# A change to a kernel

A Trainium2 kernel in Tile for eight cores. Each change is traced through the code before it is run; then its result is given, and at the end why.

## The inputs

From the reference program:

~~~python
D_MODEL = 1024
BATCH = 1
SEQ = 256
DEPTH = 2
HEAD_DIM = 64
Q_BLOCK = 128
GLA_HEADS = 4
GLA_DK = 64
GLA_DV = 128
GLA_GATE_RANK = 16
GLA_GATE_TAU = 16.0
GLA_CHUNK = 64
DSA_HEADS = 8
IDX_HEADS = 8
IDX_DIM = 64
DSA_TOPK_MAX = 256
FOX_HEADS = 8
FORGET_BIAS_MEAN = 2.0
DIL_HEADS = 8
DIL_PATTERNS = ((128, 1), (512, 4), (2048, 16))
REL_BUCKETS = 32
REL_MAX_DIST = 2048
REL_HEADS = 8
D_FF = 2816
N_EXPERTS = 8
TOP_K = 2
D_FF_EXPERT = 3584
ALPHA = (2 * DEPTH) ** 0.25
BETA = (8 * DEPTH) ** -0.25
LN_EPS = 1e-5
AB_SPLITS = (GLA_HEADS * GLA_DK, GLA_HEADS * GLA_DK, GLA_HEADS * GLA_DV, GLA_HEADS * GLA_DV, GLA_GATE_RANK,
             DSA_HEADS * HEAD_DIM, DSA_HEADS * HEAD_DIM, DSA_HEADS * HEAD_DIM,
             IDX_HEADS * IDX_DIM, IDX_DIM, IDX_HEADS)
CD_SPLITS = (FOX_HEADS * HEAD_DIM, FOX_HEADS * HEAD_DIM, FOX_HEADS * HEAD_DIM, FOX_HEADS,
             DIL_HEADS * HEAD_DIM, DIL_HEADS * HEAD_DIM, DIL_HEADS * HEAD_DIM)
W_AB = sum(AB_SPLITS)
def setup_float32(seed: int = 0) -> dict:
    key = jax.random.key(0)
    ks = iter(jax.random.split(key, 32))
    n_e = (DEPTH + 1) // 2
    n_o = DEPTH // 2
    def nrm(shape, scale):
        return jax.random.normal(next(ks), shape, jnp.float32) * scale
    return {
        "x": nrm((BATCH, SEQ, D_MODEL), 1.0),
        "ln_g": 1.0 + nrm((DEPTH, 2, D_MODEL), 0.02),
        "ln_b": nrm((DEPTH, 2, D_MODEL), 0.02),
        "rel_table": nrm((REL_BUCKETS, REL_HEADS), 0.2),
        "w_in_ab": nrm((n_e, D_MODEL, W_AB), D_MODEL ** -0.5),
        "w_gate_a": nrm((n_e, GLA_GATE_RANK, GLA_HEADS * GLA_DK), GLA_GATE_RANK ** -0.5),
        "b_gate_a": nrm((n_e, GLA_HEADS * GLA_DK), 0.1),
        "g_norm_a": 1.0 + nrm((n_e, GLA_DV), 0.02),
        "w_out_ab": nrm((n_e, MIX_AB, D_MODEL), MIX_AB ** -0.5 * BETA),
        "w_in_cd": nrm((n_o, D_MODEL, W_CD), D_MODEL ** -0.5),
        "b_forget": FORGET_BIAS_MEAN + nrm((n_o, FOX_HEADS), 0.1),
        "w_out_cd": nrm((n_o, MIX_CD, D_MODEL), MIX_CD ** -0.5 * BETA),
        "w1_dense": nrm((n_e, D_MODEL, D_FF), D_MODEL ** -0.5),
        "w3_dense": nrm((n_e, D_MODEL, D_FF), D_MODEL ** -0.5),
        "w2_dense": nrm((n_e, D_FF, D_MODEL), D_FF ** -0.5 * BETA),
        "w_router": nrm((n_o, D_MODEL, N_EXPERTS), D_MODEL ** -0.5),
        "w1_moe": nrm((n_o, N_EXPERTS, D_MODEL, D_FF_EXPERT), D_MODEL ** -0.5),
        "w3_moe": nrm((n_o, N_EXPERTS, D_MODEL, D_FF_EXPERT), D_MODEL ** -0.5),
        "w2_moe": nrm((n_o, N_EXPERTS, D_FF_EXPERT, D_MODEL), D_FF_EXPERT ** -0.5 * BETA),
    }
def setup_float32(seed=0):
    import zlib
    import numpy as np
    out = dict(_drawn_inputs(seed))
    spreads = {}
    factors = {'rel_table': 3.055,
     'w_gate_a': 2.686,
     'b_gate_a': 4.65,
     'g_norm_a': 22.365,
     'b_forget': 37.4}
    for name, (base, spread) in spreads.items():
        noise = np.random.default_rng([zlib.crc32(name.encode()), seed]).standard_normal(out[name].shape)
        drawn = base * np.exp(spread * noise) if base else spread * noise
        out[name] = jnp.asarray(drawn.astype(out[name].dtype))
    for name, factor in factors.items():
        out[name] = (out[name] * factor).astype(out[name].dtype)
    return out
def setup_inputs():
    return {k: jnp.asarray(v).astype(jnp.bfloat16) for k, v in setup_float32(0).items()}
~~~

## The kernel

This version passes the check below. Parts that the changes do not touch are left out, as marked.

~~~python
import itertools
import math
import numpy as np
import ml_dtypes
import concourse.bass as bass
from concourse import mybir
DBG = False
AX8 = ("core_a", "core_b", "hbm")
G8 = [list(range(8))]
BF = mybir.dt.bfloat16
F32 = mybir.dt.float32
ACT = mybir.ActivationFunctionType
OP = mybir.AluOpType
AX = mybir.AxisListType
ALPHA = 4.0 ** 0.25
EPS = 1e-5
NEG = -30000.0
ARS = "abs_reciprocal_sqrt_and_small"
def input_shard_spec():
    return {
        "rel_table": (None, AX8),
        "w_gate_a": (None, None, ("core_a", "core_b")),
# ... lines 23 to 32 left out
def rel_bucket(d):
    if d < 16:
        return d
    return min(31, 16 + int(np.float32(np.log(np.float32(d) / np.float32(16))) / np.float32(math.log(128.0)) * np.float32(16)))
def toeplitz_const():
    e = np.zeros((33, 384), np.float32)
    for j in range(384):
        d = 255 - j
        if d < 0:
            e[32, j] = NEG
        else:
            e[rel_bucket(d), j] = 1.0
    return e.astype(ml_dtypes.bfloat16)
def multiplicity_const():
    d = 128 + np.arange(128)[:, None] - np.arange(256)[None, :]
    mult = (d <= 128).astype(np.float32) + (d % 4 == 0) + (d % 16 == 0)
    v = np.where(d < 0, 0.0, np.where(mult == 0, NEG, np.log(np.maximum(mult, 1)))).astype(np.float32)
    hi = v.astype(ml_dtypes.bfloat16)
    lo = (v - hi.astype(np.float32)).astype(ml_dtypes.bfloat16)
    return np.stack([hi, lo], 1)
def kernel(tc, ins, outs):
    nc = tc.nc
    out = outs[0]
    V, S, T, GP = nc.vector, nc.scalar, nc.tensor, nc.gpsimd
    bf16 = ml_dtypes.bfloat16
    ET = mybir.EngineType
# ... lines 59 to 79 left out
    with tc.sbuf_pool(name="sb", bufs=1) as sp, tc.psum_pool(name="ps", bufs=1) as pp:
        def sb(name, shape, dt, off):
            return sp.tile(list(shape), dt, name=name, offset=off)
        def ps(name, bank, shape, dt=F32):
            return pp.tile(list(shape), dt, name=name, offset=bank * 2048)
        class Arena:
            def __init__(self, lo, hi):
                self.o, self.hi = lo, hi
            def __call__(self, name, shape, dt):
                n = 1
                for s in shape[1:]:
                    n *= s
                n *= 4 if dt == F32 else 2
                n = (n + 31) // 32 * 32
                o = self.o
                self.o += n
                assert self.o <= self.hi, (name, self.o, self.hi)
                return sb(name, shape, dt, o)
        def dump(name, t):
            if DBG:
                d = nc.dram_tensor("dbg_" + name, list(t.shape), t.dtype)
                nc.sync.dma_start(out=d[tuple(slice(None) for _ in t.shape)], in_=t)
        gate = [None]
        last = [None]
        def ld(t, src):
            i = nc.sync.dma_start(out=t, in_=src)
            if gate[0] is not None:
                tc.add_manual_dep(i.ins, gate[0].ins.name, mybir.DependencyInfo(mybir.DependencyClass.Sync, mybir.DependencyReason.DATA), reason="load behind send")
                gate[0] = None
            return i
        def kp(ap):
            return ap.rearrange("(k p) c -> p k c", p=128)
        with tc.manual_schedule(engines={ET.SP, ET.Activation, ET.PE, ET.DVE, ET.Pool}):
            BLK = 57344
            CR = 172032
# ... lines 115 to 134 left out
            for q in range(4):
                V.memset(wz[:, q * 128:q * 128 + 128], 0.0)
            V.memset(ones10, 2.0 ** -10)
            V.memset(ones7, 2.0 ** -7)
            for o, src, st, cm, base, cmp, fill in ((ident, ones_b, 1, -1, 0, OP.is_equal, 0.0), (tri_s, ones_b, 1, -1, 0, OP.is_ge, 0.0), (tris, ones_b, 1, -1, 0, OP.is_gt, 0.0),
                                                    (flip, ones_b, 1, 1, -127, OP.is_equal, 0.0), (foxm, wz[:, 0:128], -1, 1, 0, OP.is_ge, NEG)):
                GP.affine_select(out=o, in_=src, pattern=[[st, 128]], channel_multiplier=cm, base=base, compare_op=cmp, fill=fill)
            GP.iota(out=iota, pattern=[[1, 256]], base=1, channel_multiplier=0, allow_small_or_imprecise_dtypes=True)
            combr = ar("combr", [128, 2, 8], BF)
            pickr = ar("pickr", [128, 2, 8], BF)
            recv0 = ar.o
# ... lines 146 to 149 left out
            x2g = ar("x2g", [128, 2, 8, 128], BF)
            recv1 = ar.o
            wA = Arena(0, BLK)
            w1d = wA("w1d", [128, 8, 352], BF)
            w3d = wA("w3d", [128, 8, 352], BF)
            w2d = wA("w2d", [128, 3, 1024], BF)
            wo = wA("wo_ab", [128, 1024], BF)
            xs = wA("xs", [128, 2, 1024], BF)
            wqi = wA("wqi", [128, 8, 584], BF)
            wqk = wA("wqk", [128, 8, 256], BF)
            wv = wA("wv", [128, 8, 192], BF)
            wr = wA("wr", [128, 8, 80], BF)
            wo2 = wA("wo_cd", [128, 1024], BF)
            wcd = wA("wcd", [128, 8, 385], BF)
            wrow = wA("wrow", [8, 1024], BF)
            brow3 = wA("brow3", [1, 1024], BF)
            B1 = Arena(BLK + 4 * 16384, BLK + 7 * 16384 - 2048)
            Bt = Arena(BLK + 7 * 16384 - 2048, BLK + 7 * 16384)
            xoT = Bt("xoT", [128, 8, 32], BF)
            M1 = Bt("M1", [128, 256], BF)
            Lm = Bt("Lm", [128, 2, 256], BF)
            def wcols(off, n):
                return kp(wab[:, bass.ds(off, n)])
            ld(xs[:, 0], ins["x"][0, 0:128, :])
            ld(xs[:, 1], ins["x"][0, 128:256, :])
            rel = B1("rel", [33, 1], BF)
            V.memset(rel[:], 1.0)
            toe = B1("toe", [33, 384], BF)
            ld(toe[:], toe_d[:, :])
            ld(rel[0:32, :], ins["rel_table"][:, :])
            ld(wqi[:, :, 512:584], kp(wab[:, 3600:3672]))
            wg = B1("wg", [80, 64], BF)
            smallb = B1("smallb", [128, 4], BF)
            def wqi_part(q):
                ld(wqi[:, q * 2:q * 2 + 2, 0:512], kp(wab[q * 256:q * 256 + 256, 3088:3600]))
# ... lines 185 to 189 left out
            delta_s = cf[:]
            GP.dma_start(out=cf[:], in_=cf_d[:, :])
            GP.dma_start(out=wg[64:80, :], in_=ins["w_gate_a"][0])
            GP.dma_start(out=smallb[64:128, 0:1], in_=ins["b_gate_a"][0].rearrange("(p o) -> p o", o=1))
            GP.dma_start(out=smallb[0:64, 1:2], in_=ins["g_norm_a"][0].rearrange("(p o) -> p o", o=1))
            caus_s = B1("caus", [32, 256], F32)
            lnrow = B1("lnrow", [64, 128], BF)
# ... lines 197 to 206 left out
            def blk_part(i, which, q):
                ws, nm, o = (w1b, "w1", 0) if which == 1 else (w3b, "w3", 8192)
                if ws[i] is None:
                    ws[i] = sb(f"{nm}b{i}", [128, 8, 512], BF, BLK + i * 16384 + o)
                src = kp(ins[f"{nm}_moe"][0, 0][:, i * 512:(i + 1) * 512])
                k0, k1 = q
                ld(ws[i][:, k0:k1], src[:, k0:k1])
            def w2_part(i, f0, f1):
                if w2c[i] is None:
                    w2c[i] = sb(f"w2c{i}", [128, 28, 256], BF, i * 14336)
                src = kp(ins["w2_moe"][0, 0][:, i * 256:(i + 1) * 256])
                ld(w2c[i][:, f0:f1], src[:, f0:f1])
            w1s, w3s = kp(ins["w1_dense"][0]), kp(ins["w3_dense"][0])
            stream = []
            for t, src in ((w1d, w1s), (w3d, w3s)):
                for h in range(2):
                    stream.append((1.1, lambda t=t, src=src, h=h: ld(t[:, h * 4:h * 4 + 4], src[:, h * 4:h * 4 + 4])))
            for f in range(3):
                stream.append((0.8, lambda f=f: ld(w2d[0:(128, 128, 96)[f], f, :], ins["w2_dense"][0, f * 128:f * 128 + (128, 128, 96)[f], :])))
            for i, o in enumerate((0, 1544, 512, 2056, 1024, 2568)):
                if i == 2:
                    stream.append((0.05, lambda: ld(lnrow[0:32, :], ins["ln_g"].rearrange("l i (m p) -> (l i m) p", p=128))))
                if i == 3:
                    stream.append((0.05, lambda: ld(lnrow[32:64, :], ins["ln_b"].rearrange("l i (m p) -> (l i m) p", p=128))))
                    stream.append((0.4, lambda: ld(Lm[:].rearrange("p a b -> p (a b)"), mul_d[:, :])))
                stream.append((0.73, lambda i=i, o=o: ld(wcd[:, :, i * 64:(i + 1) * 64], kp(wcdi[:, bass.ds(pid * 64 + o, 64)]))))
            stream.append((0.45, lambda: ld(wcd[:, :, 384:385], kp(wcdi[:, bass.ds(pid + 1536, 1)]))))
            stream.append((0.4, lambda: ld(wo2[0:64], ins["w_out_cd"][0, bass.ds(pid * 64, 64), :])))
            stream.append((0.4, lambda: ld(wo2[64:128], ins["w_out_cd"][0, bass.ds(pid * 64 + 512, 64), :])))
            for i in range(7):
                for w in (1, 3):
                    for q, kk in enumerate(((0, 1), (1, 3), (3, 5), (5, 7), (7, 8))):
                        stream.append((0.4 * (kk[1] - kk[0]), lambda i=i, w=w, kk=kk: blk_part(i, w, kk)))
                        if (i, w, q) == (0, 1, 1):
                            stream.append((0.1, lambda: ld(wrow[:], ins["w_router"][0].rearrange("(k p) e -> k (p e)", p=128))))
                        if (i, w, q) == (1, 3, 1):
                            stream.append((0.05, lambda: ld(brow3[:], ins["ln_b"][1, 0:1, :])))
                        if (i, w, q) == (0, 1, 2):
                            stream.append((0.06, lambda: ld(bfg[:], bass.AP(tensor=ins["b_forget"], offset=0, ap=[[0, 128], [1, 1]]))))
                        if (i, w, q) == (1, 1, 1):
                            stream.append((0.06, lambda: ld(oneh[:], oneh_d[bass.ds(pid * 128, 128), :])))
            for i in range(4):
                for f0, f1 in ((0, 7), (7, 14), (14, 21), (21, 28)) if i < 3 else ((0, 7), (7, 14), (14, 21), (21, 25), (25, 28)):
                    stream.append((1.39, lambda i=i, f0=f0, f1=f1: w2_part(i, f0, f1)))
            stream.reverse()
            def win(us):
                while stream and us > 0:
                    d, f = stream.pop()
                    us -= d
                    f()
            V.memset(bias[:, 0:1], EPS)
            V.memset(bias[:, 1:2], 1.0)
            eps_b, one_b = bias[:, 0:1], bias[:, 1:2]
            def layernorm(pool, tag, halves, resid, li, own, own_b, stat_bank, split=False, pre=None, post=None, spaced=False):
                if pre:
                    S.preload_act_table_set(pre)
                z = pool(tag + "z", [128, 8, 32], F32)
                zz = pool(tag + "zz", [128, 2, 8, 32], BF)
                st = ps(tag + "st", stat_bank, [128, 2, 32])
                done = [0, 0]
                def stats(m1):
                    for m in range(done[1], m1):
                        T.matmul(out=st[:], lhsT=ones10, rhs=zz[:, :, m, :], start=(m == 0), stop=(m == 7))
                    done[1] = m1
                lag = []
                for c, y in enumerate(halves):
                    hs = slice(*PCS[c])
                    V.scalar_tensor_tensor(out=z[:, hs], in0=resid[:, hs], scalar=ALPHA, in1=y, op0=OP.mult, op1=OP.add)
                    S.activation(out=zz[:, 1, hs], in_=z[:, hs], func=ACT.Square)
                    lag.append(hs)
                    while len(lag) > (0 if spaced or c == 2 else 1):
                        h = lag.pop(0)
                        V.tensor_copy(out=zz[:, 0, h], in_=z[:, h])
                    if spaced and c:
                        stats(PCS[c - 1][1])
                if spaced:
                    warm(2, 5)
                stats(8)
                sm = pool(tag + "sm", [128, 3, 32], F32)
                V.tensor_copy(out=sm[:, 0], in_=st[:, 0])
                def bc(a):
                    return a.unsqueeze(1).to_broadcast([128, 8, 32])
                mean = sm[:, 0].unsqueeze(1).to_broadcast([128, 4, 32])
                V.tensor_tensor(out=z[:, 0:4], in0=z[:, 0:4], in1=st[:, 0].unsqueeze(1).to_broadcast([128, 4, 32]), op=OP.subtract)
                V.tensor_tensor(out=sm[:, 1], in0=sm[:, 0], in1=sm[:, 0], op=OP.mult)
                V.tensor_tensor(out=z[:, 4:8], in0=z[:, 4:8], in1=mean, op=OP.subtract)
                V.scalar_tensor_tensor(out=sm[:, 1], in0=st[:, 1], scalar=EPS, in1=sm[:, 1], op0=OP.add, op1=OP.subtract)
                S.activation(out=sm[:, 2], in_=sm[:, 1], func=ACT.Abs_reciprocal_sqrt)
                if post:
                    S.preload_act_table_set(post)
                H = (slice(0, 4), slice(4, 8))
                rstd = sm[:, 2].unsqueeze(1).to_broadcast([128, 4, 32])
                for h in H:
                    V.tensor_tensor(out=z[:, h], in0=z[:, h], in1=lngb[:, li * 8 + h.start:li * 8 + h.stop].unsqueeze(2).to_broadcast([128, 4, 32]), op=OP.mult)
                if split and own is not None:
                    zf = pool(tag + "zf", [128, 8, 32], F32)
                    for h in H:
                        V.tensor_tensor(out=zf[:, h], in0=z[:, h], in1=rstd, op=OP.mult)
                for h in H:
                    last[0] = V.tensor_tensor(out=own_b[:, h], in0=z[:, h], in1=rstd, op=OP.mult)
                if split and own is not None:
                    z = zf
                elif own is not None:
                    V.tensor_tensor(out=z[:], in0=z[:], in1=bc(sm[:, 2]), op=OP.mult)
                lb = lngb[:, 32 + li * 8:40 + li * 8].unsqueeze(2).to_broadcast([128, 8, 32])
                def add_shift():
                    V.tensor_tensor(out=own, in0=z[:], in1=lb, op=OP.add)
                return z, add_shift
            PCS = ((0, 4), (4, 6), (6, 8))
            nwarm = [0]
            def warm(n, bank):
                nwarm[0] += 1
                w = ps(f"warm{nwarm[0]}", bank, [128, 512])
                for i in range(n):
                    T.matmul(out=w[:], lhsT=wz[:, 0:128], rhs=wz[:], start=True, stop=True)
            def att_bias(tag, sbank, terms):
                sps = ps(tag + "S", sbank, [128, 384])
                for n, (l, r1, r0) in enumerate(terms):
                    T.matmul(out=sps[:, 384 - r1.shape[1]:384], lhsT=l, rhs=r1, start=(n == 0), stop=False)
                    T.matmul(out=sps[:, 0:128], lhsT=l, rhs=r0, start=False, stop=False)
                return sps
            def att_s(sps, q, k, stop=True):
                T.matmul(out=sps[:, 128:384], lhsT=q[:, 128:256], rhs=k, start=False, stop=False)
                T.matmul(out=sps[:, 0:128], lhsT=q[:, 0:128], rhs=k[:, 0:128], start=False, stop=stop)
            def att_max(pool, tag, sps, add1, add0):
                lg = pool(tag + "lg", [128, 384], F32)
                st = pool(tag + "st", [128, 8], F32)
                pb = pool(tag + "pb", [128, 384], BF)
                for j, a, b, ad in ((1, 128, 384, add1), (0, 0, 128, add0)):
                    V.tensor_tensor_reduce(out=lg[:, a:b], in0=sps[:, a:b], in1=ad, scale=-1.0, scalar=3e38, op0=OP.add, op1=OP.min, accum_out=st[:, j:j + 1])
                    S.activation(out=pb[:, a:b], in_=lg[:, a:b], func=ACT.Exp, bias=st[:, j:j + 1], scale=-1.0, accum_out=st[:, 2 + j:3 + j])
                return st, pb
            def att_norm(st, pb):
                for j, a, b in ((1, 128, 384), (0, 0, 128)):
                    V.reciprocal(out=st[:, 4 + j:5 + j], in_=st[:, 2 + j:3 + j])
                    V.tensor_scalar(out=pb[:, a:b], in0=pb[:, a:b], scalar1=st[:, 4 + j:5 + j], scalar2=None, op0=OP.mult)
                return pb
            def att_t(pool, tag, pb, tbank):
                pt = ps(tag + "PT", tbank, [128, 3, 128], BF)
                for i in (1, 2, 0):
                    T.transpose(out=pt[:, i], in_=pb[:, i * 128:(i + 1) * 128], identity=ident)
                return pt, pool(tag + "ptb", [128, 3, 128], BF)
            def att_o(ptb, v, o_ps):
                T.matmul(out=o_ps[:, 128:256], lhsT=v[0], rhs=ptb[:, 1], start=True, stop=False)
                T.matmul(out=o_ps[:, 128:256], lhsT=v[1], rhs=ptb[:, 2], start=False, stop=True)
                T.matmul(out=o_ps[:, 0:128], lhsT=v[0], rhs=ptb[:, 0], start=True, stop=True)
            def sjp(ap):
                return ap.rearrange("f (j S p) -> f S j p", j=2, S=8)
            def slot(ysend, m):
                c = [c for c in range(3) if PCS[c][0] <= m < PCS[c][1]][0]
                a, b = PCS[c]
                return c, ysend[:, a * 256:b * 256].rearrange("p (S m t) -> p S m t", S=8, m=b - a), m - a
            def evac(ysend, yps, m):
                dst = slot(ysend, m)[1][:, :, m - PCS[slot(ysend, m)[0]][0], :]
                src = yps.rearrange("p (S t) -> p S t", S=8)
                if m % 2:
                    last[0] = V.tensor_copy(out=dst, in_=src)
                else:
                    S.activation(out=dst, in_=src, func=ACT.Copy)
            def outproj(cc, sems, tag, w, oT, ysend, banks, dst):
                for m in range(8):
                    yps = ps(f"{tag}{m}", banks[m], [128, 256])[:]
                    T.matmul(out=yps, lhsT=w[:, m * 128:(m + 1) * 128], rhs=sjp(oT[:]), start=True, stop=True)
                    evac(ysend, yps, m)
                    if m in (3, 5, 7):
                        a2a(cc, sems, m // 2 - 1, dst, ysend)
            def piece(t, c):
                a, b = PCS[c]
                return t[:, a * 256:b * 256]
            def pview(t, c):
                return piece(t, c).rearrange("p (R f) -> p R f", R=8)
            def ysum(cc, sems, tag, yr, banks):
                for c in range(3):
                    cc.wait_inc(cc.sems[sems[c]], 16, acquire=[piece(yr, c)])
                    n = PCS[c][1] - PCS[c][0]
                    y = ps(f"{tag}{c}", banks[c], [128, n, 32])
                    for R in range(8):
                        T.matmul(out=y[:].rearrange("p m t -> p (m t)"), lhsT=ident, rhs=pview(yr, c)[:, R], start=(R == 0), stop=(R == 7))
                    yield y[:]
            def a2a(cc, sems, c, dst, src):
                cc.remote_dma_broadcast_einops(pview(dst, c), pview(src, c), remote_sem=cc.sems[sems[c]], rearrange="R p S f -> S p R f")
                gate[0] = last[0]
            def ag(cc, sems, dst, src):
                for h in range(2):
                    cc.remote_dma_broadcast_einops(dst[:, h], src[:, h * 4:h * 4 + 4].rearrange("p m t -> p (m t)"), remote_sem=cc.sems[sems[h]], repeat="R p f -> S p R f")
                gate[0] = last[0]
            def agrows(cc, i, dst, src):
                cc.remote_dma_broadcast_einops(dst[:], src[:], remote_sem=cc.sems[i], repeat="R (j p) f -> S (R p) j f", sizes={"j": 2})
                gate[0] = last[0]
            def rows(cc, i, tag, dst, row, banks, brow, hooks={}):
                ots = [ps(f"{tag}{q}", banks[q], [32, 256]) for q in range(4)]
                for q in range(4):
                    T.matmul(out=ots[q][:], lhsT=ones_b[0:1, 0:32], rhs=brow[0:1, q * 256:(q + 1) * 256], start=True, stop=False)
                yield
                for q in range(4):
                    for m in range(2):
                        T.matmul(out=ots[q][:, m * 128:(m + 1) * 128], lhsT=xob[:, q * 2 + m], rhs=ident, start=False, stop=(m == 1))
                n = len(dst) if isinstance(dst, list) else 2
                w = 1024 // n
                for q in range(4):
                    o, f = row[:, q * 256:(q + 1) * 256], ots[q][:]
                    if q % 2 == 0:
                        S.activation(out=o, in_=f, func=ACT.Copy)
                    else:
                        last[0] = V.tensor_copy(out=o, in_=f)
                    if q in hooks:
                        hooks[q]()
                    h, r = divmod((q + 1) * 256, w)
                    if r == 0:
                        agrows(cc, i + h - 1, dst[h - 1][:] if isinstance(dst, list) else dst[:, :, h * w - w:h * w], row[:, h * w - w:h * w])
                yield
            def token_norm(pool, tag, ysums, resid, diag, grow, brow, rbanks, sbank, wbank, col, raw=None):
                z = pool(tag + "z", [128, 8, 32], F32)
                zz = pool(tag + "zz", [128, 2, 8, 32], BF)
                st = ps(tag + "st", sbank, [1, 2, 32])
                ots = [ps(f"{tag}o{q}", rbanks[q], [32, 256]) for q in range(4)]
                def accum(c):
                    ms = range(*PCS[c])
                    for m in ms:
                        T.matmul(out=st[:], lhsT=ones10[:, 0:1], rhs=zz[:, :, m, :], start=(m == 0), stop=(m == 7))
                    for m in ms:
                        for i in range(2):
                            T.matmul(out=col[:, i:i + 1], lhsT=zz[:, i, m, :], rhs=ones10[:, 0:1], start=(raw is None and m == 0 and i == 0), stop=(m == 7 and i == 1))
                    for m in ms:
                        if raw is not None:
                            raw(z, m)
                    for m in ms:
                        T.matmul(out=ots[m // 2][:, m % 2 * 128:m % 2 * 128 + 128], lhsT=zz[:, 0, m, :], rhs=diag[:, m], start=(m % 2 == 0), stop=False)
                for c, y in enumerate(ysums):
                    hs = slice(*PCS[c])
                    V.scalar_tensor_tensor(out=z[:, hs], in0=resid[:, hs], scalar=ALPHA, in1=y, op0=OP.mult, op1=OP.add)
                    S.activation(out=zz[:, 1, hs], in_=z[:, hs], func=ACT.Square)
                    V.tensor_copy(out=zz[:, 0, hs], in_=z[:, hs])
                    if c:
                        accum(c - 1)
                yield z, zz
                accum(2)
                warm(1, wbank)
                rw = pool(tag + "rw", [1, 4, 32], F32)
                cl = pool(tag + "cl", [32, 8], F32)
                rwb = pool(tag + "rwb", [1, 2, 32], BF)
                S.activation(out=rw[:, 1], in_=st[:, 0], func=ACT.Square)
                S.activation(out=cl[:, 2:3], in_=col[:, 0:1], func=ACT.Square)
                V.tensor_tensor(out=rw[:, 1], in0=st[:, 1], in1=rw[:, 1], op=OP.min)
                V.tensor_scalar(out=rwb[:, 0], in0=st[:, 0], scalar1=-1.0, scalar2=None, op0=OP.mult)
                V.scalar_tensor_tensor(out=rw[:, 2], in0=st[:, 1], scalar=EPS, in1=rw[:, 1], op0=OP.add, op1=OP.subtract)
                V.tensor_tensor(out=cl[:, 2:3], in0=col[:, 1:2], in1=cl[:, 2:3], op=OP.min)
                V.scalar_tensor_tensor(out=cl[:, 3:4], in0=col[:, 1:2], scalar=EPS, in1=cl[:, 2:3], op0=OP.add, op1=OP.subtract)
                S.activation(out=rwb[:, 1], in_=rw[:, 2], func=ACT.Sqrt)
                S.activation(out=cl[:, 5:6], in_=cl[:, 3:4], func=ACT.Sqrt)
                V.reciprocal(out=cl[:, 4:5], in_=cl[:, 5:6])
                for i, w in enumerate((grow, brow)):
                    for q in range(4):
                        T.matmul(out=ots[q][:], lhsT=rwb[:, i], rhs=w[0:1, q * 256:(q + 1) * 256], start=False, stop=(i == 1))
                yield rw, cl, ots
            def token_rows(cc, i, dst, row, ots, rstd, hooks={}):
                n = len(dst) if isinstance(dst, list) else 2
                w = 1024 // n
                for q in range(4):
                    o = row[:, q * 256:(q + 1) * 256]
                    if q % 2 == 0:
                        S.activation(out=o, in_=ots[q][:], func=ACT.Copy, scale=rstd)
                    else:
                        last[0] = V.tensor_scalar(out=o, in0=ots[q][:], scalar1=rstd, scalar2=None, op0=OP.mult)
                    if q in hooks:
                        hooks[q]()
                    h, r = divmod((q + 1) * 256, w)
                    if r == 0:
                        agrows(cc, i + h - 1, dst[h - 1][:] if isinstance(dst, list) else dst[:, :, h * w - w:h * w], row[:, h * w - w:h * w])
            def diag_of(t, li):
                GP.tensor_tensor(out=t[:], in0=ident.unsqueeze(1).to_broadcast([128, 8, 128]), in1=lngb[:, li * 8:li * 8 + 8].unsqueeze(2).to_broadcast([128, 8, 128]), op=OP.mult)
            with tc.collective(replica_groups=G8, shared_outs=[maskr[:], o1r[:], x1g[:], y1r[:], x2g[:]], sems=11) as cc:
                warm(6, 7)
                xT = B1("xT", [128, 8, 256], BF)
                xTv = xT[:].rearrange("q k (j t) -> q k j t", j=2)
# ... lines 482 to 499 left out
                scr = nc.dram_tensor("toescr", [1, 384], BF)
# ... lines 501 to 542 left out
                def topk(a, b):
                    for r in range(a, b):
                        V.max(out=top8[:, r], in_=work[:])
                        V.match_replace(out=work[:], in_to_replace=top8[:, r], in_values=work[:], imm_value=-3e38)
# ... lines 547 to 619 left out
                def KX(i):
                    return Kx[H2, i].rearrange("p a b -> p (a b)")
# ... lines 622 to 625 left out
                def at_mm(o, l, q0):
                    T.matmul(out=o, lhsT=l, rhs=qt[H2, q0:q0 + 64], start=True, stop=True)
# ... lines 628 to 645 left out
                S.activation(out=sq[:], in_=gops[:], func=ACT.Square)
                cc.wait_inc(cc.sems[0], 16, acquire=[maskr[:]])
                T.matmul(out=dS[:, 128:384], lhsT=ident, rhs=maskr[:, 1], start=False, stop=False)
                T.matmul(out=dS[:, 0:128], lhsT=ident, rhs=maskr[:, 0, 0:128], start=False, stop=True)
# ... lines 650 to 697 left out
                def ffn_h(f):
                    n = 128 if f < 2 else 96
                    hps = [ps(f"hps{f}{i}", ((4, 5), (6, 3), (4, 5))[f][i], [128, 256]) for i in range(2)]
                    for h in range(2):
                        if f == 0:
                            cc.wait_inc(cc.sems[(3, 9)[h]], 16, acquire=[x1g[:, h]])
                        for i, w in enumerate((w1d, w3d)):
                            for k in range(h * 4, h * 4 + 4):
# ... lines 706 to 709 left out
                def ffn_y(f):
                    n = 128 if f < 2 else 96
                    for m in range(8):
                        T.matmul(out=yb[m // 2][:, m % 2], lhsT=w2d[0:n, f, m * 128:(m + 1) * 128], rhs=hT[0:n, f], start=(f == 0 and m % 2 == 0), stop=(f == 2 and m % 2 == 1))
# ... lines 714 to 755 left out
                for h in range(2):
                    cc.wait_inc(cc.sems[(6, 10)[h]], 16, acquire=[x2g[:, h]])
                    for i in range(2):
                        for k in range(h * 4, h * 4 + 4):
# ... lines 760 to 788 left out
            v2 = cA("v2", [128, 2, 128], BF)
            S.activation(out=v2[:], in_=vtr[:], func=ACT.Copy)
            odps = ps("odps", 7, [128, 256])
            ofps = ps("ofps", 5, [128, 256])
            warm(2, 6)
            dPT, dptb = att_t(cA, "dil", dP, 3)
            S.activation(out=dptb[:], in_=dPT[:], func=ACT.Copy)
            att_norm(fSt, fP)
            warm(1, 6)
            fPT, fptb = att_t(cA, "fox", fP, 2)
            V.tensor_copy(out=fptb[:], in_=fPT[:])
            att_o(dptb, [v2[:, j, 64:128] for j in range(2)], odps[64:128])
            o2T = cA("o2T", [128, 256], BF)
            S.activation(out=o2T[64:128], in_=odps[64:128], func=ACT.Copy)
            att_o(fptb, [v2[:, j, 0:64] for j in range(2)], ofps[0:64])
            S.activation(out=o2T[0:64], in_=ofps[0:64], func=ACT.Copy)
            warm(1, 6)
            o2send = Arena(recv1, 212800)("o2send", [128, 2048], BF)
            rA = Arena(recv0, recv1)
            outq = [rA(f"outq{h}", [128, 2, 256], BF) for h in range(4)]
            o2r = rA("o2r", [128, 2048], BF)
            x3r = rA("x3r", [128, 2, 1024], BF)
            y2r = rA("y2r", [128, 2048], BF)
            Xg = sb("Xg", [128, 8, 256], BF, recv0 + 4096)
            GT = rA("GT", [128, 2, 256], BF)
            with tc.collective(replica_groups=G8, shared_outs=[t[:] for t in outq] + [o2r[:], x3r[:], combr[:], pickr[:], y2r[:]], sems=14) as cc:
                outproj(cc, (0, 1, 4), "op2", wo2, o2T, o2send, (4, 0, 1, 2, 3, 7, 6, 5), o2r)
                lps = ps("lps", 0, [32, 8])
                for k in range(8):
                    T.matmul(out=lps[:], lhsT=lngb[:, 48 + k:49 + k].to_broadcast([128, 32]), rhs=wrt[:, k], start=(k == 0), stop=False)
                warm(3, 2)
                win(5.2)
                mA = Arena(recv1, 212800)
                hM = mA("hM", [128, 28, 256], BF)
                sil = mA("sil", [128, 2, 2, 256], BF)
                hA = Arena(recv1 + 4096, recv1 + 14336)
                GP.memset(sil[:], 0.0)
                x3o = x1o
                orow = hA("orow3", [32, 1024], BF)
                rt = hA("rt", [32, 32], F32)
                comb = hA("comb", [32, 8], BF)
                lsb = hA("lsb", [32, 8], F32)
                pick = hA("pick", [32, 8], BF)
                hooks = {}
                send_rows = rows(cc, 5, "otp3", x3r, orow, (7, 3, 1, 2), brow3, hooks)
                next(send_rows)
                z3, shift = layernorm(hA, "l3", ysum(cc, (0, 1, 4), "os2", o2r, (4, 6, 4)), x2o[:], 2, x3o[:], xob[:], 5, True, ARS, "silu_and_others")
                warm(4, 4)
                for k in range(8):
                    T.matmul(out=lps[:], lhsT=z3[:, k], rhs=wrt[:, k], start=False, stop=(k == 7))
                V.max(out=rt[:, 0:8], in_=lps[:])
                V.tensor_copy(out=lsb[:], in_=lps[:])
                last[0] = V.tensor_scalar(out=pick[:], in0=lsb[:], scalar1=rt[:, 1:2], scalar2=None, op0=OP.is_ge)
                agrows(cc, 2, pickr, pick)
                win(0.3)
                V.tensor_scalar(out=rt[:, 8:9], in0=rt[:, 0:1], scalar1=rt[:, 1:2], scalar2=-0.5, op0=OP.add, op1=OP.mult)
                def gates():
                    S.activation(out=rt[:, 16:24], in_=lsb[:], func=ACT.Tanh, bias=rt[:, 8:9])
                    V.tensor_scalar(out=rt[:, 24:32], in0=lsb[:], scalar1=rt[:, 1:2], scalar2=0.5, op0=OP.is_ge, op1=OP.mult)
                def send_gates():
                    V.scalar_tensor_tensor(out=comb[:], in0=rt[:, 16:24], scalar=1.0, in1=rt[:, 24:32], op0=OP.add, op1=OP.mult)
                hooks[0] = gates
                hooks[2] = send_gates
                next(send_rows)
                agrows(cc, 3, combr, comb)
                shift()
                dump("x3o", x3o[:])
                dump("comb", comb[:])
                warm(7, 4)
                win(1000.0)
                cc.wait_inc(cc.sems[2], 16, acquire=[pickr[:]])
                gt = hA("gt", [128, 2, 8], F32)
                gsel = sb("gsel", [128, 2], F32, recv1 + 16384)
                mkb = hA("mkb", [128, 2], BF)
                for j in range(2):
                    V.scalar_tensor_tensor(out=gt[:, j], in0=pickr[:, j], scalar=1.0, in1=oneh[:], op0=OP.mult, op1=OP.mult, accum_out=mkb[:, j:j + 1])
                pps = ps("pps", 5, [128, 4])
                T.matmul(out=pps[:, 2:3], lhsT=ones_b, rhs=mkb[:, 0:1], start=True, stop=False)
                T.matmul(out=pps[:, 2:3], lhsT=ones_b, rhs=mkb[:, 1:2], start=False, stop=True)
                T.matmul(out=pps[:, 0:1], lhsT=tris, rhs=mkb[:, 0:1], start=True, stop=True)
                T.matmul(out=pps[:, 1:2], lhsT=ones_b, rhs=mkb[:, 0:1], start=True, stop=False)
                T.matmul(out=pps[:, 1:2], lhsT=tris, rhs=mkb[:, 1:2], start=False, stop=True)
                warm(2, 4)
                cnt = sb("cnt", [1, 1], mybir.dt.int32, recv1 + 16384 + 32)
                V.tensor_scalar(out=cnt[:], in0=pps[0:1, 2:3], scalar1=1.0, scalar2=None, op0=OP.max)
                pos = hA("pos", [128, 2], F32)
                V.scalar_tensor_tensor(out=pos[:], in0=pps[:, 0:2], scalar=1.0, in1=mkb[:], op0=OP.add, op1=OP.mult)
                P = [sb(f"P{j}", [128, 256], BF, x2off + j * 512) for j in range(2)]
                for j in range(2):
# ... lines 878 to 891 left out
                for h in range(2):
                    cc.wait_inc(cc.sems[5 + h], 16, acquire=[x3r[:, :, h * 512:h * 512 + 512]])
                    for j in range(2):
                        for k in range(h * 4, h * 4 + 4):
                            T.matmul(out=xps[k // 2][:, k % 2].shape_from_register(rPE), lhsT=x3r[:, j, k * 128:(k + 1) * 128], rhs=P[j][:].shape_from_register(rPE), start=(j == 0 and k % 2 == 0), stop=(j == 1 and k % 2 == 1))
                for k2 in range(4):
                    o_, i_ = Xg[:, k2 * 2:k2 * 2 + 2], xps[k2][:]
                    if k2 % 2:
                        V.tensor_copy(out=o_.shape_from_register(shp["DVE"][1]), in_=i_.shape_from_register(shp["DVE"][1]))
                    else:
                        S.activation(out=o_.shape_from_register(shp["ACT"][1]), in_=i_.shape_from_register(shp["ACT"][1]), func=ACT.Copy)
                rW = T.shape_register(8)
                def filler(k):
                    nwarm[0] += 1
                    w = ps(f"warm{nwarm[0]}", 6, [128, 512])
                    for i in range(k):
                        T.matmul(out=w[:].shape_from_register(rW), lhsT=wz[:, 0:128], rhs=wz[:].shape_from_register(rW), start=True, stop=True)
                rT2, rS2, rD2 = T.shape_register(6), T.shape_register(7), V.shape_register(6)
                cc.wait_inc(cc.sems[3], 16, acquire=[combr[:]])
                for j in range(2):
                    V.scalar_tensor_tensor(out=gt[:, j], in0=combr[:, j], scalar=1.0, in1=oneh[:], op0=OP.mult, op1=OP.mult, accum_out=gsel[:, j:j + 1])
                for j in range(2):
                    V.tensor_scalar(out=P[j][:], in0=P[j][:], scalar1=gsel[:, j:j + 1], scalar2=None, op0=OP.mult)
                def back_maps():
                    gtp = ps("gtp", 3, [128, 2, 256], BF)
                    for j in range(2):
                        for st in range(2):
                            T.transpose(out=gtp[:, st, j * 128:(j + 1) * 128], in_=P[j][:, st * 128:(st + 1) * 128], identity=ident)
                    for st in range(2):
                        V.tensor_copy(out=GT[:, st].rearrange("s (S j p) -> s S j p", S=8, j=2), in_=sjp(gtp[:, st]))
                    two = (nreg["PE"] + 127) // 256
                    T.move_shape([rW], [[(1, ((328 - nreg["PE"]) // 256) * 511 + 1)]])
                    T.move_shape([rT2], [[(1, two * 127 + 1)]])
                    T.move_shape([rS2], [[(1, two * 255 + 1)]])
                    V.move_shape([rD2], [[(1, ((nreg["DVE"] + 127) // 256) * 127 + 129)]])
                for f in range(28):
                    hps = ps(f"mh{f}", 4 + f % 4, [128, 2, 256])
                    b, fo = f // 4, (f % 4) * 128
                    for i, w in enumerate((w1b[b], w3b[b])):
                        for k in range(8):
                            T.matmul(out=hps[:, i].shape_from_register(rPE), lhsT=w[:, k, fo:fo + 128], rhs=Xg[:, k].shape_from_register(rPE), start=(k == 0), stop=(k == 7))
# ... lines 933 to 936 left out
                    if f == 2:
                        back_maps()
                S.preload_act_table_set("sqrt_and_others")
                eA = Arena(BLK, BLK + 20480)
                y2s = eA("y2s", [128, 2048], BF)
                yT = eA("yT", [128, 3, 256], BF)
                GP.memset(yT[:], 0.0)
                ysd = eA("ysd", [128, 2, 2, 128], BF)
                GP.memset(ysd[:], 0.0)
                dg4 = eA("dg4", [128, 8, 128], BF)
                diag_of(dg4, 3)
                def down_y(m, fs, yps):
                    for f in fs:
                        T.matmul(out=yps[:].shape_from_register(rPE), lhsT=w2c[m // 2][:, f, (m % 2) * 128:(m % 2) * 128 + 128], rhs=hM[:, f].shape_from_register(rPE), start=(f == 0), stop=(f == 27))
                    if fs[-1] == 27:
                        S.activation(out=yT[:, m % 2 + m // 7].shape_from_register(shp["ACT"][0]), in_=yps[:].shape_from_register(shp["ACT"][0]), func=ACT.Copy)
                def down_t(m):
                    tps = ps(f"mt{m}", 2 + m % 2, [128, 2, 128], BF)
                    T.transpose(out=tps[:, 0], in_=yT[:, m % 2 + m // 7, 0:128], identity=ident)
                    T.matmul(out=tps[:, 1].shape_from_register(rT2), lhsT=yT[:, m % 2 + m // 7, 128:256], rhs=ident.shape_from_register(rT2), is_transpose=True)
                    V.tensor_copy(out=ysd[:, m % 2].rearrange("p a b -> p (a b)").shape_from_register(rD2), in_=tps[:].rearrange("p a b -> p (a b)").shape_from_register(rD2))
# ... lines 958 to 1005 left out
                for h in range(4):
                    hs = slice(h * 256, h * 256 + 256)
                    cc.wait_inc(cc.sems[9 + h], 16, acquire=[outq[h][:]])
                    nc.sync.dma_start(out=ov[:, :, hs], in_=outq[h][:])
~~~

## The check

Each version is built for the chip and then run in the instruction-level simulator with its race detector on. The run must end, and the outputs must be finite and agree with the reference within bounds. A version can fail by a data race, a semaphore race, a deadlock, NaN or inf, wrong values, a read of memory that it has not written, or a refusal by the build. The simulator fills memory that was never written with NaN and refuses most reads of bytes that still belong to an earlier tile. Tile gives a tile its slot at its first write; tiles of one tag take their slots in the order in which the code first writes them, while other ready work may be reordered; a deadlock over slots is found when the kernel is built.

## Change 1, to the kernel above

~~~diff
--- before.py
+++ after.py
@@ -163,6 +163,7 @@
             wcd = wA("wcd", [128, 8, 385], BF)
             wrow = wA("wrow", [8, 1024], BF)
             brow3 = wA("brow3", [1, 1024], BF)
+            grow3 = wA("grow3", [1, 1024], BF)
             B1 = Arena(BLK + 4 * 16384, BLK + 7 * 16384 - 2048)
             Bt = Arena(BLK + 7 * 16384 - 2048, BLK + 7 * 16384)
             xoT = Bt("xoT", [128, 8, 32], BF)
@@ -241,6 +242,8 @@
                             stream.append((0.1, lambda: ld(wrow[:], ins["w_router"][0].rearrange("(k p) e -> k (p e)", p=128))))
                         if (i, w, q) == (1, 3, 1):
                             stream.append((0.05, lambda: ld(brow3[:], ins["ln_b"][1, 0:1, :])))
+                        if (i, w, q) == (1, 3, 2):
+                            stream.append((0.05, lambda: ld(grow3[:], ins["ln_g"][1, 0:1, :])))
                         if (i, w, q) == (0, 1, 2):
                             stream.append((0.06, lambda: ld(bfg[:], bass.AP(tensor=ins["b_forget"], offset=0, ap=[[0, 128], [1, 1]]))))
                         if (i, w, q) == (1, 1, 1):
@@ -415,7 +418,7 @@
                     if r == 0:
                         agrows(cc, i + h - 1, dst[h - 1][:] if isinstance(dst, list) else dst[:, :, h * w - w:h * w], row[:, h * w - w:h * w])
                 yield
-            def token_norm(pool, tag, ysums, resid, diag, grow, brow, rbanks, sbank, wbank, col, raw=None):
+            def token_norm(pool, tag, ysums, resid, diag, grow, brow, rbanks, sbank, wbank, col, raw=None, mid=None):
                 z = pool(tag + "z", [128, 8, 32], F32)
                 zz = pool(tag + "zz", [128, 2, 8, 32], BF)
                 st = ps(tag + "st", sbank, [1, 2, 32])
@@ -423,13 +426,13 @@
                 def accum(c):
                     ms = range(*PCS[c])
                     for m in ms:
+                        if raw is not None:
+                            raw(z, m)
+                    for m in ms:
                         T.matmul(out=st[:], lhsT=ones10[:, 0:1], rhs=zz[:, :, m, :], start=(m == 0), stop=(m == 7))
                     for m in ms:
                         for i in range(2):
                             T.matmul(out=col[:, i:i + 1], lhsT=zz[:, i, m, :], rhs=ones10[:, 0:1], start=(raw is None and m == 0 and i == 0), stop=(m == 7 and i == 1))
-                    for m in ms:
-                        if raw is not None:
-                            raw(z, m)
                     for m in ms:
                         T.matmul(out=ots[m // 2][:, m % 2 * 128:m % 2 * 128 + 128], lhsT=zz[:, 0, m, :], rhs=diag[:, m], start=(m % 2 == 0), stop=False)
                 for c, y in enumerate(ysums):
@@ -448,12 +451,16 @@
                 S.activation(out=rw[:, 1], in_=st[:, 0], func=ACT.Square)
                 S.activation(out=cl[:, 2:3], in_=col[:, 0:1], func=ACT.Square)
                 V.tensor_tensor(out=rw[:, 1], in0=st[:, 1], in1=rw[:, 1], op=OP.min)
-                V.tensor_scalar(out=rwb[:, 0], in0=st[:, 0], scalar1=-1.0, scalar2=None, op0=OP.mult)
+                V.tensor_scalar(out=rwb[:, 0] if mid is None else rw[:, 0], in0=st[:, 0], scalar1=-1.0, scalar2=None, op0=OP.mult)
                 V.scalar_tensor_tensor(out=rw[:, 2], in0=st[:, 1], scalar=EPS, in1=rw[:, 1], op0=OP.add, op1=OP.subtract)
                 V.tensor_tensor(out=cl[:, 2:3], in0=col[:, 1:2], in1=cl[:, 2:3], op=OP.min)
                 V.scalar_tensor_tensor(out=cl[:, 3:4], in0=col[:, 1:2], scalar=EPS, in1=cl[:, 2:3], op0=OP.add, op1=OP.subtract)
-                S.activation(out=rwb[:, 1], in_=rw[:, 2], func=ACT.Sqrt)
+                S.activation(out=rwb[:, 1] if mid is None else rw[:, 3], in_=rw[:, 2], func=ACT.Sqrt)
                 S.activation(out=cl[:, 5:6], in_=cl[:, 3:4], func=ACT.Sqrt)
+                if mid is not None:
+                    V.tensor_copy(out=rwb[:, 0], in_=rw[:, 0])
+                    S.activation(out=rwb[:, 1], in_=rw[:, 3], func=ACT.Copy)
+                    mid(rw)
                 V.reciprocal(out=cl[:, 4:5], in_=cl[:, 5:6])
                 for i, w in enumerate((grow, brow)):
                     for q in range(4):
@@ -813,9 +820,11 @@
             GT = rA("GT", [128, 2, 256], BF)
             with tc.collective(replica_groups=G8, shared_outs=[t[:] for t in outq] + [o2r[:], x3r[:], combr[:], pickr[:], y2r[:]], sems=14) as cc:
                 outproj(cc, (0, 1, 4), "op2", wo2, o2T, o2send, (4, 0, 1, 2, 3, 7, 6, 5), o2r)
-                lps = ps("lps", 0, [32, 8])
-                for k in range(8):
-                    T.matmul(out=lps[:], lhsT=lngb[:, 48 + k:49 + k].to_broadcast([128, 32]), rhs=wrt[:, k], start=(k == 0), stop=False)
+                lps = ps("lps", 0, [32, 10])
+                gbps = ps("gbps", 2, [1, 16])
+                for i in range(2):
+                    for k in range(8):
+                        T.matmul(out=gbps[:, i * 8:i * 8 + 8], lhsT=lngb[:, (16, 48)[i] + k:(17, 49)[i] + k], rhs=wrt[:, k], start=(k == 0), stop=(k == 7))
                 warm(3, 2)
                 win(5.2)
                 mA = Arena(recv1, 212800)
@@ -829,31 +838,45 @@
                 comb = hA("comb", [32, 8], BF)
                 lsb = hA("lsb", [32, 8], F32)
                 pick = hA("pick", [32, 8], BF)
-                hooks = {}
-                send_rows = rows(cc, 5, "otp3", x3r, orow, (7, 3, 1, 2), brow3, hooks)
-                next(send_rows)
-                z3, shift = layernorm(hA, "l3", ysum(cc, (0, 1, 4), "os2", o2r, (4, 6, 4)), x2o[:], 2, x3o[:], xob[:], 5, True, ARS, "silu_and_others")
-                warm(4, 4)
-                for k in range(8):
-                    T.matmul(out=lps[:], lhsT=z3[:, k], rhs=wrt[:, k], start=False, stop=(k == 7))
-                V.max(out=rt[:, 0:8], in_=lps[:])
-                V.tensor_copy(out=lsb[:], in_=lps[:])
+                dg3 = hA("dg3", [128, 8, 128], BF)
+                diag_of(dg3, 2)
+                onef = hA("onef", [1, 128], F32)
+                GP.memset(onef[:], 1.0)
+                wrtg = hA("wrtg", [128, 8, 8], F32)
+                gb = hA("gb", [1, 16], F32)
+                V.tensor_copy(out=gb[:], in_=gbps[:])
+                V.tensor_tensor(out=wrtg[:], in0=wrt[:], in1=lngb[:, 16:24].unsqueeze(2).to_broadcast([128, 8, 8]), op=OP.mult)
+                S.preload_act_table_set("sqrt_and_others")
+                def raw_logits(z, m):
+                    T.matmul(out=lps[:, 0:8], lhsT=z[:, m], rhs=wrtg[:, m], start=(m == 0), stop=False)
+                def end_logits(rw):
+                    T.matmul(out=lps[:, 0:8], lhsT=rw[:, 0], rhs=gb[:, 0:8], start=False, stop=False)
+                    T.matmul(out=lps[:, 0:8], lhsT=rw[:, 3], rhs=gb[:, 8:16], start=False, stop=True)
+                tn = token_norm(hA, "l3", ysum(cc, (0, 1, 4), "os2", o2r, (4, 6, 4)), x2o[:], dg3, grow3, brow3, (7, 3, 1, 2), 5, 6, lps[:, 8:10], raw_logits, end_logits)
+                z3, _ = next(tn)
+                rw3, cl3, ots3 = next(tn)
+                V.max(out=rt[:, 0:8], in_=lps[:, 0:8])
+                V.tensor_copy(out=lsb[:], in_=lps[:, 0:8])
                 last[0] = V.tensor_scalar(out=pick[:], in0=lsb[:], scalar1=rt[:, 1:2], scalar2=None, op0=OP.is_ge)
                 agrows(cc, 2, pickr, pick)
                 win(0.3)
+                token_rows(cc, 5, x3r, orow, ots3, cl3[:, 4:5])
+                S.preload_act_table_set("silu_and_others")
                 V.tensor_scalar(out=rt[:, 8:9], in0=rt[:, 0:1], scalar1=rt[:, 1:2], scalar2=-0.5, op0=OP.add, op1=OP.mult)
-                def gates():
-                    S.activation(out=rt[:, 16:24], in_=lsb[:], func=ACT.Tanh, bias=rt[:, 8:9])
-                    V.tensor_scalar(out=rt[:, 24:32], in0=lsb[:], scalar1=rt[:, 1:2], scalar2=0.5, op0=OP.is_ge, op1=OP.mult)
-                def send_gates():
-                    V.scalar_tensor_tensor(out=comb[:], in0=rt[:, 16:24], scalar=1.0, in1=rt[:, 24:32], op0=OP.add, op1=OP.mult)
-                hooks[0] = gates
-                hooks[2] = send_gates
-                next(send_rows)
+                V.tensor_scalar(out=rt[:, 9:10], in0=rt[:, 8:9], scalar1=cl3[:, 4:5], scalar2=None, op0=OP.mult)
+                S.activation(out=rt[:, 16:24], in_=lsb[:], func=ACT.Tanh, bias=rt[:, 9:10], scale=cl3[:, 4:5])
+                V.tensor_scalar(out=rt[:, 24:32], in0=lsb[:], scalar1=rt[:, 1:2], scalar2=0.5, op0=OP.is_ge, op1=OP.mult)
+                V.reciprocal(out=rw3[:, 2], in_=rw3[:, 3])
+                bps = ps("bps", 6, [128, 2, 32])
+                for i, q in enumerate((0, 2)):
+                    T.matmul(out=bps[:, i], lhsT=onef[:], rhs=rw3[:, q], start=True, stop=True)
+                for i, op in enumerate((OP.add, OP.mult)):
+                    V.tensor_tensor(out=z3[:], in0=z3[:], in1=bps[:, i].unsqueeze(1).to_broadcast([128, 8, 32]), op=op)
+                V.scalar_tensor_tensor(out=comb[:], in0=rt[:, 16:24], scalar=1.0, in1=rt[:, 24:32], op0=OP.add, op1=OP.mult)
                 agrows(cc, 3, combr, comb)
-                shift()
-                dump("x3o", x3o[:])
-                dump("comb", comb[:])
+                def own_rows():
+                    for o, a, li, op in ((z3, z3, 16, OP.mult), (x3o, z3, 48, OP.add)):
+                        V.tensor_tensor(out=o[:], in0=a[:], in1=lngb[:, li:li + 8].unsqueeze(2).to_broadcast([128, 8, 32]), op=op)
                 warm(7, 4)
                 win(1000.0)
                 cc.wait_inc(cc.sems[2], 16, acquire=[pickr[:]])
@@ -907,12 +930,13 @@
                     for i in range(k):
                         T.matmul(out=w[:].shape_from_register(rW), lhsT=wz[:, 0:128], rhs=wz[:].shape_from_register(rW), start=True, stop=True)
                 rT2, rS2, rD2 = T.shape_register(6), T.shape_register(7), V.shape_register(6)
-                cc.wait_inc(cc.sems[3], 16, acquire=[combr[:]])
-                for j in range(2):
-                    V.scalar_tensor_tensor(out=gt[:, j], in0=combr[:, j], scalar=1.0, in1=oneh[:], op0=OP.mult, op1=OP.mult, accum_out=gsel[:, j:j + 1])
-                for j in range(2):
-                    V.tensor_scalar(out=P[j][:], in0=P[j][:], scalar1=gsel[:, j:j + 1], scalar2=None, op0=OP.mult)
                 def back_maps():
+                    own_rows()
+                    cc.wait_inc(cc.sems[3], 16, acquire=[combr[:]])
+                    for j in range(2):
+                        V.scalar_tensor_tensor(out=gt[:, j], in0=combr[:, j], scalar=1.0, in1=oneh[:], op0=OP.mult, op1=OP.mult, accum_out=gsel[:, j:j + 1])
+                    for j in range(2):
+                        V.tensor_scalar(out=P[j][:], in0=P[j][:], scalar1=gsel[:, j:j + 1], scalar2=None, op0=OP.mult)
                     gtp = ps("gtp", 3, [128, 2, 256], BF)
                     for j in range(2):
                         for st in range(2):
~~~

### Trace

1. Diff, hunk by hunk.
- Load arena: `grow3` [1,1024] BF joins `wA`, after `brow3`.
- Stream: `ld(grow3[:], ...)` at (1,3,2).
- `token_norm`: a `mid` argument; `raw` moves ahead of the `st` and `col` matmuls.
- Statistics: with `mid`, the negated mean and std go to `rw[:, 0]` and `rw[:, 3]`, are copied to `rwb`, then `mid(rw)` runs.
- Router start: `lps` becomes [32,10] in bank 0; `gbps` [1,16] appears in bank 2.
- Norm 3: `layernorm`/`rows` give way to `token_norm`/`token_rows`; `dg3`, `onef`, `wrtg`, `gb` enter `hA`; `bps` enters bank 6; `shift()` becomes `own_rows`.
- Expert part: the wait on `cc.sems[3]`, the `gt`/`gsel` products and the `P` scaling move into `back_maps`, with `own_rows` first.

2. Space in `wA`, in bytes: w1d 5632, w3d 5632, w2d 6144, wo 2048, xs 4096, wqi 9344, wqk 4096, wv 3072, wr 1280, wo2 2048, wcd 6176, wrow 2048, brow3 2048. That is 53664. With `grow3`, 55712 is below 57344, and `wA` has 1632 bytes left.

3. Does `hA` hold the new tiles? Its range is recv1+4096 to recv1+14336, 10240 bytes. orow 2048, rt 128, and comb, lsb and pick at 32 each make 2272. dg3 2048, onef 512, wrtg 256 and gb 64 reach 5152. From `token_norm`, z 1024, zz 1024, rw 512, cl 32 and rwb 128 reach 7872. gt 64, mkb 32 and pos 32 reach 8000. The printed allocations fit.

4. PSUM flags in `lps`: can `col`, with no start, add to stale values? For m=0 `raw_logits` has start=True on columns 0:8. The Trainium skill's PSUM page says this clears the bits of the whole bank over the written quadrant, here 32 partitions. `raw` now precedes `col`, so the first matmul on columns 8 and 9 overwrites and the later ones add. No second start reaches bank 0 within the group. The reordering is what keeps `col` from adding to stale values.

5. `gbps` in bank 2: `warm(3, 2)` is written before `V.tensor_copy(out=gb[:], in_=gbps[:])`. Is that a cycle? The PE must hold the warm matmuls until DVE has copied `gbps`. DVE has before it only the odd `evac` copies, which need earlier PE work, then the `gb` copy. That copy needs only the `gbps` matmuls. The wait runs from PE to DVE and does not return, so ownership can advance. The tile `l3o3` in bank 2 comes after.

6. Arithmetic: raw logits are z·(g·w) − mean·(g·w summed) + std·(b·w summed), and std times the true logits results. `pick` compares in the same scale. The tanh argument is scaled by `cl3[:, 4:5]` and its bias `rt[:, 9:10]` is −0.5(r0+r1) times the same factor. `own_rows` completes ((z−mean)/std)·g+b. The values agree. `z3` += `bps` uses one PSUM operand; the 1-partition fp32 operands match on K=1. Semaphores 2, 3, 5 and 6 each still have one send.

7. `grow3` and `brow3`: both are read inside `token_norm`, before `win(0.3)` and `win(1000.0)`. w2c[3] starts at 43008 and covers both rows, but it is late in the stream. Whether `win(5.2)` could reach it depends on omitted calls; the printed lines show no such case.

8. Removed order: previously `gt`, `gsel` and `comb` were all finished before the f loop, and `shift()` before `win(1000.0)`. Now `back_maps()` is called at `if f == 2`. Which memory do its operands use? `z3` is an `hA` tile at offset 5152 within it, so recv1+9248 to recv1+10272. `gt` is also in `hA`, at or beyond recv1+11968.

9. `hM = mA("hM", [128, 28, 256], BF)` begins at recv1 and has 14336 bytes: recv1 to recv1+14336. All of `hA` lies within it. Rows by hand: f=0 writes recv1..+512, f=2 up to +1536, f=8 first reaches +4096, f=27 ends at +14336. By bytes alone, rows 0 to 2 miss `z3` and `gt`. But does the ownership go by row or by tile?

10. A tile receives its place at its first write, as a whole, and an earlier tile is released only after all its accessors. `hM`'s first write is in f=0, in the omitted lines 933 to 936: the loop must put its product there before the down projection reads `hM[:, f]`. The write therefore needs all overlapping earlier tiles released. `z3` was written by `token_norm`, and `gt` in the `pickr` loop, so both already own bytes.

11. When do they release? `own_rows()` reads and rewrites `z3`, then reads it for `x3o`; `V.scalar_tensor_tensor(out=gt[:, j], in0=combr[:, j], ...)` writes `gt`. All are DVE instructions issued after f=0, 1 and 2. The gated product comes from PSUM `hps`, which GPSIMD cannot read, and ScalarE's affine form does not multiply two streams, so DVE is the likely writer of `hM`. Under `manual_schedule` with DVE listed, the order is fixed: DVE's f=0 write waits for a release that its own later instructions must give. That is a cycle on one engine.

12. Could another engine write `hM` and break it? Then `hM`'s write would wait on DVE's `back_maps`, whose `gtp` transposes on PE come only after the `P` scaling, so it might advance; but the elementwise product makes that unlikely. Before the change, the last DVE accesses of `gt` and `z3` preceded f=0, so the release was available. `gsel` lies outside, at recv1+16384, which helps its own bytes and does nothing for `gt` or `z3`.

13. Weighing: sums, formulas and semaphore counts hold. The ownership cycle between `hM` and `z3`/`gt` is met on every schedule if releases are by tile; as the build finds slot cycles, it would appear there. Row-wise tracking would remove the cycle, since f=8 follows `back_maps`. The forecast is a deadlock.

Verdict before the run: it deadlocks (chance of passing: 24 in 100).

### Result

The version deadlocked.

~~~text
concourse.bass_interp.DeadlockException: Deadlock detected!
Tile yT_2125 (needed by I-2126, InstMemset from kernel.py::967) is waiting for a slot of tag 'offset=61440 bytes=1536 bufs=1 align_bytes=32' of pool 'sb' (bufs=1); live tiles on the bytes of that tag's free slots: w1b0_188.
Tile hM_1207 (needed by I-1522, InstTensorTensor from kernel.py::960) is waiting for a slot of tag 'offset=196192 bytes=14336 bufs=1 align_bytes=32' of pool 'sb' (bufs=1); live tiles on the bytes of that tag's free slots: gt_1405, l3z_1224.
Tile gbrow40_2473 (needed by I-2475, InstDMACopy from kernel.py::105) is waiting for a slot of tag 'offset=68096 bytes=2048 bufs=1 align_bytes=32' of pool 'sb' (bufs=1); live tiles on the bytes of that tag's free slots: w3b0_192.
If tiles on the same bytes must be live at the same time, give one of them other bytes, for example with offset= or a larger ring window.
Core 0, ins I-1541, InstTensorCopy from kernel.py::959 deadlocked waiting for instruction I-1522, InstTensorTensor from kernel.py::960 to start in instruction I-1541
Core 0, ins I-1542, InstTensorTensor from kernel.py::960 deadlocked waiting for instruction I-1541, InstTensorCopy from kernel.py::959 to complete in instruction I-1542
Core 0, ins I-1560, InstActivation from kernel.py::958 deadlocked waiting for instruction I-1522, InstTensorTensor from kernel.py::960 to complete in instruction I-1560
Core 0, ins I-1561, InstTensorCopy from kernel.py::959 deadlocked waiting for instruction I-1522, InstTensorTensor from kernel.py::960 to complete in instruction I-1561
Core 0, ins I-1561, InstTensorCopy from kernel.py::959 deadlocked waiting for instruction I-1560, InstActivation from kernel.py::958 to complete in instruction I-1561
Core 0, ins I-1562, InstTensorTensor from kernel.py::960 deadlocked waiting for instruction I-1561, InstTensorCopy from kernel.py::959 to complete in instruction I-1562
[cut]
~~~

## Why change 1 failed

Another version passed the same check. Against the failing version (the hunks that bear on the fault; 3 others are left out):

~~~diff
--- before.py
+++ after.py
@@ -874,13 +883,12 @@
                     V.tensor_tensor(out=z3[:], in0=z3[:], in1=bps[:, i].unsqueeze(1).to_broadcast([128, 8, 32]), op=op)
                 V.scalar_tensor_tensor(out=comb[:], in0=rt[:, 16:24], scalar=1.0, in1=rt[:, 24:32], op0=OP.add, op1=OP.mult)
                 agrows(cc, 3, combr, comb)
-                def own_rows():
-                    for o, a, li, op in ((z3, z3, 16, OP.mult), (x3o, z3, 48, OP.add)):
-                        V.tensor_tensor(out=o[:], in0=a[:], in1=lngb[:, li:li + 8].unsqueeze(2).to_broadcast([128, 8, 32]), op=op)
+                for o, a, li, op in ((z3, z3, 16, OP.mult), (x3o, z3, 48, OP.add)):
+                    V.tensor_tensor(out=o[:], in0=a[:], in1=lngb[:, li:li + 8].unsqueeze(2).to_broadcast([128, 8, 32]), op=op)
                 warm(7, 4)
                 win(1000.0)
                 cc.wait_inc(cc.sems[2], 16, acquire=[pickr[:]])
-                gt = hA("gt", [128, 2, 8], F32)
+                gt = sb("gt", [128, 2, 8], F32, recv1 + 16384 + 64)
                 gsel = sb("gsel", [128, 2], F32, recv1 + 16384)
                 mkb = hA("mkb", [128, 2], BF)
                 for j in range(2):
@@ -931,7 +939,6 @@
                         T.matmul(out=w[:].shape_from_register(rW), lhsT=wz[:, 0:128], rhs=wz[:].shape_from_register(rW), start=True, stop=True)
                 rT2, rS2, rD2 = T.shape_register(6), T.shape_register(7), V.shape_register(6)
                 def back_maps():
-                    own_rows()
                     cc.wait_inc(cc.sems[3], 16, acquire=[combr[:]])
                     for j in range(2):
                         V.scalar_tensor_tensor(out=gt[:, j], in0=combr[:, j], scalar=1.0, in1=oneh[:], op0=OP.mult, op1=OP.mult, accum_out=gsel[:, j:j + 1])
~~~

Rule, from the message and the check's wording: a tile takes all its bytes at its first write and waits until every earlier tile on them is released.

`hM` covers 196192 to 210528 (14336 bytes). `l3z` (recv1+9248, 1024 bytes) and `gt` (recv1+11968, 64 bytes) lie inside. The change puts their last accesses in `back_maps()`, called under `if f == 2`: `own_rows()` rewrites and reads `z3`, then the `combr` products write `gt`. `hM`'s first write, I-1522, an InstTensorTensor, comes earlier in the f loop (likely f=0), so it waits for releases that only later DVE work gives. Under `manual_schedule` that work cannot move ahead. The message names exactly these two live tiles.

The waits of `yT` on `w1b0` and `gbrow40` on `w3b0` likely follow: the PE transposes in `back_maps` need `P`, scaled on the blocked DVE, before f=3's reads of `w1b[0]` and `w3b[0]`.

Before change 1, `shift()` and the `gt` products preceded the loop. The repair cures it: the two `z3` operations run inline before `win(1000.0)`, `own_rows()` leaves `back_maps`, and `gt` moves to recv1+16448 (212640), beyond `hM` and clear of `sil`, `gsel` and `cnt`.

On a chip. The build stops while the instructions are being ordered, so no program exists and nothing reaches a chip.

The trace in hindsight. The forecast was right. Step 11 decided it, on step 10's whole-tile ownership. The recount agrees: `wA` 55712 bytes, `hA` 8000, `z3` at recv1+9248, `gt` at recv1+11968, and row 8 the first to start at recv1+4096.

Steps 10 to 12 rested on left-out lines and on DVE as "the likely writer of `hM`". The message settles this as far as an InstTensorTensor needing `hM`, blocked by `gt` and `l3z`. I-1541, an InstTensorCopy, waits for I-1522 to start, which fits two instructions in one engine's order. The next product, I-1542, waits for that copy to complete, so step 11's ground against GPSIMD, that the product comes straight from PSUM, is not shown, though its conclusion stands. It also settles the doubt left in steps 9 and 13: tracking is by tile, not by row.

Step 5's bank 2 question draws no line in the printed part of the message. The statistics in `lps[:, 8:10]` (step 4) were not run, and the printed hunks do not show whether the passing version keeps them there. The trace named no second fault.

To carry over. When a tile's last use is moved into a loop that first writes another tile over the same bytes, check that this use still precedes that first write in the issue order. Compare whole byte ranges, not the rows written so far.
